# A change to a kernel

A Trainium2 kernel in raw Bass. Each change is traced through the code before it is run; then its result is given, and at the end why.

## The inputs

From the reference program:

~~~python
D_MODEL = 1024
BATCH = 1
SEQ = 512
DEPTH = 1
DEC_BATCH = 8
DEC_SEQ = 8
PAST_LEN = 4096
PAGE_SIZE = 128
D_MIX = D_MODEL
DN_HEADS = 4
DN_DK = 128
DN_DV = 128
DN_QK = DN_HEADS * DN_DK
DN_V = DN_HEADS * DN_DV
DN_CONV = 4
DN_CHUNK = 64
QKV_DIM = 2 * DN_QK + DN_V
SG_GROUPS = 4
SG_CH = (D_MIX - DN_V) // SG_GROUPS
SG_WIDTH = SG_GROUPS * SG_CH
SG_CHUNK = 128
P_IN = QKV_DIM + DN_V + 2 * DN_HEADS + 2 * SG_WIDTH
MEM_LEN = 256
MEM_HEADS = 4
MEM_HD = D_MODEL // MEM_HEADS
PEER_HEADS = 8
PEER_NKEYS = 128
PEER_NEXP = PEER_NKEYS * PEER_NKEYS
PEER_DKEY = 128
PEER_TOPK = 16
PEER_BLOCK = 128
EPS = 1e-6
kernel_name = 'hymba_deltanet_sgu_peer_step'
F32 = jnp.float32
~~~

The reference program's inputs, by name, type and shape:

~~~text
x_prompt: float32 [1, 512, 1024]
x_sample: float32 [8, 8, 1024]
state_delta: float32 [1, 8, 4, 128, 128]
state_conv: float32 [1, 8, 3, 1536]
cache_mem_k: float32 [1, 8, 256, 4, 256]
cache_mem_v: float32 [1, 8, 256, 4, 256]
mem_prompt: float32 [1, 256, 1024]
w_in: float32 [1, 1024, 3080]
conv_w: float32 [1, 4, 1536]
a_log: float32 [1, 4]
dt_bias: float32 [1, 4]
o_norm_g: float32 [1, 128]
sg_ln_g: float32 [1, 4, 128]
sg_ln_b: float32 [1, 4, 128]
sg_w: float32 [1, 4, 128, 128]
sg_b: float32 [1, 4, 128]
w_out: float32 [1, 1024, 1024]
norm_mix_g: float32 [1, 1024]
norm_mem_g: float32 [1, 1024]
mem_norm_g: float32 [1, 1024]
w_mq: float32 [1, 1024, 1024]
w_mk: float32 [1, 1024, 1024]
w_mv: float32 [1, 1024, 1024]
w_mo: float32 [1, 1024, 1024]
norm_ffn_g: float32 [1, 1024]
peer_wq: float32 [1, 1024, 1024]
peer_keys: float32 [1, 8, 2, 128, 64]
peer_u: float32 [1, 16384, 1024]
peer_v: float32 [1, 16384, 1024]
final_norm_g: float32 [1024]
~~~

## The kernel

This version passes the check below. Parts that the changes do not touch are left out, as marked.

~~~python
from contextlib import ExitStack
import numpy as np
import concourse.bass as bass
from concourse import mybir
F32 = mybir.dt.float32
F32R = mybir.dt.float32r
BF16 = mybir.dt.bfloat16
U32 = mybir.dt.uint32
ALU = mybir.AluOpType
ACT = mybir.ActivationFunctionType
AX = mybir.AxisListType.X
P = 128
D = 1024
KT = D // P
# ... lines 15 to 18 left out
NT = SEQ + NS
# ... lines 20 to 25 left out
NKEY = 128
PH = 8
TOPK = 16
# ... lines 29 to 31 left out
C_ID, C_INCL, C_STRICT, C_ONES, C_IOTA, C_LVL = 0, 128, 256, 384, 512, 640
# ... lines 33 to 40 left out
G_MIX, G_MEM, G_MEMKV, G_FFN, G_FINAL, G_O, G_N = 0, 8, 16, 24, 32, 40, 41
# ... lines 42 to 63 left out
def over(ap, axis, n):
    a = ap.unsqueeze(axis)
    shape = list(a.shape)
    shape[axis] = n
    return a.broadcast_to(shape)
def last(ap, n):
    return ap.broadcast_to(list(ap.shape)[:-1] + [n])
class Chain:
    def __init__(self, eng, sem):
        self.eng, self.sem, self.n = eng, sem, 0
    def after(self, ins):
        self.n += 1
        ins.then_inc(self.sem, 1)
        self.eng.wait_ge(self.sem, self.n)
# ... lines 78 to 80 left out
def norm_sums(pe, cst, sq, ps, n, squares, sums, bank=0):
# ... lines 82 to 87 left out
def norm_root(act, cst, ps, n, rstd, sums, roots, bank=0):
# ... lines 89 to 91 left out
def norm_scale(dve, chain, gains, g0, x, n, rstd, out, roots, normed, follow=None):
# ... lines 93 to 107 left out
WHOLE = [(0, 0, HALF), (1, HALF, HALF)]
class SplitTiles:
    def __init__(self, nc, ctx, sem, name, first=None):
        sb = lambda n, s, dt=F32: ctx.enter_context(nc.sbuf_tensor(name + n, s, dt))
        self.raw = sb("w_raw", [P, 3, KT, P])
        if first is None:
            hi, lo = sb("w_hi", [P, 2, KT, P], F32R), sb("w_lo", [P, 2, KT, P], F32R)
            self.hi, self.lo = [hi[:, 0], hi[:, 1]], [lo[:, 0], lo[:, 1]]
        else:
            self.hi, self.lo = ([nc.alloc_sbuf_tensor_at(name + n, [P, KT, P], F32R, offset=first + i * 4 * D)[:, :, :]]
                                for i, n in enumerate(("w_hi0", "w_lo0")))
        self.loaded = [sem(f"{name}w_loaded{i}") for i in range(3)]
        self.high, self.low, self.used = sem(name + "w_high"), sem(name + "w_low"), sem(name + "w_used")
    def second(self, nc, ctx, name):
# ... lines 122 to 138 left out
    def products(self, pe, m, ps, slot, xhi, xlo, chunks=WHOLE, parts=None):
# ... lines 140 to 148 left out
def split_input_high(act, x, xhi, ready, high):
    for k in range(KT):
        act.wait_ge(ready, k + 1)
        act.copy(xhi[:, k, :], x[:, k, 0:xhi.shape[2]]).then_inc(high, 1)
def split_input_low(dve, x, xhi, xlo, high, low, k):
    dve.wait_ge(high, k + 1)
    dve.tensor_tensor(xlo[:, k, :], x[:, k, 0:xhi.shape[2]], xhi[:, k, :].bitcast(F32), ALU.subtract
                      ).then_inc(low, 1)
def mixer_inputs(nc, io, sem, hT, cst, gains, rows, ps, cT, zT, vv, gate):
    with ExitStack() as ctx:
        def sb(name, shape, dt=F32):
            return ctx.enter_context(nc.sbuf_tensor("in_" + name, shape, dt))
# ... lines 161 to 172 left out
        tiles = SplitTiles(nc, ctx, sem, "in_")
        h_loaded, loaded = sem("in_h_loaded"), sem("in_loaded")
        squares, sums, roots, normed = sem("in_squares"), sem("in_sums"), sem("in_roots"), sem("in_normed")
        high, low = sem("in_high"), sem("in_low")
# ... lines 177 to 186 left out
        ITEMS = [("tile", 0), ("ab", 0)] + [("tile", m) for m in range(1, 13)]
# ... lines 188 to 193 left out
        place = {item: i for i, item in enumerate(ITEMS)}
# ... lines 195 to 198 left out
        def _(sp):
            for k in range(KT):
                sp.dma_start(hT[:, k, :], io["xT"][:, k, :]).then_inc(h_loaded, 16)
            sp.dma_start(cst[:, :], io["consts"]).then_inc(loaded, 16)
            sp.dma_start(gains[:, :], io["gains"]).then_inc(loaded, 16)
            sp.dma_start(wab[:, :, :], w_in[:, :, 2048:2056]).then_inc(loaded, 16)
            for m in range(3):
                tiles.load(sp, m, w_in[:, :, COLS[m]:COLS[m] + P])
            sp.dma_start(cw[:, :, :], io["conv_w"]).then_inc(loaded, 16)
            sp.dma_start(stc[:, :, :, :], io["state_conv"]).then_inc(loaded, 16)
            sp.dma_start(rows[:, :], io["rows"].partition_broadcast(P)).then_inc(loaded, 16)
# ... lines 210 to 222 left out
        def _(pe):
            pe.wait_ge(loaded, 96)
            norm_sums(pe, cst, nT, ps, NT, squares, sums)
            for i, (kind, x) in enumerate(ITEMS):
# ... lines 227 to 243 left out
                else:
                    pe.wait_ge(taken, place["tile", GV + 3] + 1)
# ... lines 246 to 250 left out
        def _(act):
# ... lines 252 to 254 left out
            act.wait_ge(loaded, 96)
# ... lines 256 to 265 left out
            for i, (kind, x) in enumerate(ITEMS):
                s = 2 * (i % 4)
                if kind == "tile":
                    if x + 1 < len(COLS):
                        tiles.split_high(act, x + 1)
                    act.wait_ge(tiles.used, x + 1)
# ... lines 272 to 274 left out
                if kind == "ab":
                    act.copy(gate[:, 0:4, :], ps[:, s, 0:32].rearrange("p (i c) -> p i c", c=8))
                    act.copy(gate[0:NS, 4, :], ps[0:NS, s, 32:40]).then_inc(taken, 1)
# ... lines 278 to 309 left out
        def _(dve):
# ... lines 311 to 315 left out
            dve.wait_ge(loaded, 96)
# ... lines 317 to 321 left out
            for m in range(QKV_TILES):
                dve.wait_ge(taken, place["tile", m] + 1)
# ... lines 324 to 346 left out
            for m in range(8):
                dve.wait_ge(taken, place["l2", m] + 1)
# ... lines 349 to 357 left out
            dve.tensor_reduce(st[:, 1, :], sqv, AX, ALU.add).then_inc(ln_vars, 1)
# ... lines 359 to 362 left out
            dve.tensor_tensor(vv[:, :, :], vv[:, :, :], over(rows[:, R_LNB:R_LNB + 512], 1, 5),
                              ALU.add).then_inc(ln_done, 1)
            dve.wait_ge(gate_exps, 1)
            dve.tensor_scalar(gw[:, 2, :], gw[:, 1, :], 1.0, None, ALU.add).then_inc(gate_ln_in, 1)
# ... lines 367 to 373 left out
def mixer_core(nc, io, sem, cst, gains, rows, ps, cT, zT, vv, gate, tiles, stored):
    NTILE = len(TILES)
    with ExitStack() as ctx:
        def sb(name, shape, dt=F32):
            return ctx.enter_context(nc.sbuf_tensor("dl_" + name, shape, dt))
# ... lines 379 to 393 left out
        X = sb("X", [P, 2, H, P])
# ... lines 395 to 405 left out
        loaded, wS_zero, wS_loaded, states = (sem("dl_loaded"), sem("dl_wS_zero"), sem("dl_wS_loaded"),
# ... lines 407 to 438 left out
        def _(sp):
            sp.dma_start(wT[:, :, :], io["sg_wT"].rearrange("g s t -> s g t")).then_inc(loaded, 16)
# ... lines 441 to 680 left out
        def _(act):
# ... lines 682 to 710 left out
            def take_values(i):
# ... lines 712 to 714 left out
                act.copy(vn[:, i % 2, :, :], ps[:, 1, 0:512].rearrange("p (h v) -> p h v", h=H)).then_inc(vn_ready, 1)
# ... lines 716 to 743 left out
            act.copy(vns, ps[0:NS, 4, 0:512].rearrange("p (h v) -> p h v", h=H)).then_inc(vns_ready, 1)
# ... lines 745 to 751 left out
            act.copy(cT[:, 8:12, SEQ:NT], ps[:, 5, 0:H * NS].rearrange("p (h n) -> p h n", h=H)).then_inc(os_out, 1)
# ... lines 753 to 760 left out
        def _(dve):
# ... lines 762 to 782 left out
            def products(i):
# ... lines 784 to 803 left out
            dve.wait_ge(loaded, 16)
# ... lines 805 to 808 left out
            for j, (l, i) in enumerate(STEPS):
# ... lines 810 to 821 left out
                dve.tensor_tensor(Em[0:n, i, :, 0:n], Em[0:n, i, :, 0:n], hn(4 + j % 2, n, n),
                                  ALU.subtract).then_inc(de_done, 1)
# ... lines 824 to 838 left out
            def remainder(i):
# ... lines 840 to 845 left out
                dve.tensor_tensor(R[:, :, :], bv[:, i], t3, ALU.subtract).then_inc(r_ready, 1)
# ... lines 847 to 858 left out
            def key_mask(h):
                if h >= 2:
                    dve.wait_ge(ks_done, h - 1)
                dve.tensor_tensor(km[:, h % 2], over(cT[:, 4 + h, SEQ:NT], 1, NB), colb, ALU.mult).then_inc(km_ready, 1)
            def sample_remainder():
# ... lines 864 to 867 left out
                dve.tensor_tensor(Rs, bv[0:NS, 4], t3, ALU.subtract).then_inc(rs_ready, 1)
# ... lines 869 to 911 left out
def mixer_output(nc, io, sem, hT, ps, cT, tiles, stored):
    with ExitStack() as ctx:
# ... lines 914 to 916 left out
        high, low, added = sem("ou_high"), sem("ou_low"), sem("ou_added")
# ... lines 918 to 929 left out
        def _(act):
            for k in range(KT):
                act.copy(ohi[:, k, :], cT[:, 8 + k, :]).then_inc(high, 1)
# ... lines 933 to 943 left out
        def _(dve):
            for k in range(KT):
                dve.wait_ge(high, k + 1)
                dve.tensor_tensor(olo[:, k, :], cT[:, 8 + k, :], ohi[:, k, :].bitcast(F32), ALU.subtract
                                  ).then_inc(low, 1)
            for m in range(KT):
                dve.wait_ge(tiles.used, m + 1)
                dve.tensor_tensor(in2(hT[:, m]), in2(hT[:, m]), pair(ps, m, NT), ALU.add).then_inc(added, 1)
def memory_attention(nc, io, sem, hT, cst, gains, ps):
# ... lines 953 to 956 left out
    RING = 7
    LAST = len(TILES) - 1
    with ExitStack() as ctx:
        def sb(name, shape, dt=F32):
            return ctx.enter_context(nc.sbuf_tensor("at_" + name, shape, dt))
# ... lines 962 to 978 left out
        tiles = SplitTiles(nc, ctx, sem, "at_")
# ... lines 980 to 984 left out
        high, low = sem("at_high"), sem("at_low")
# ... lines 986 to 988 left out
        scores, maxed, exped, scaled = sem("at_scores"), sem("at_maxed"), sem("at_exped"), sem("at_scaled")
# ... lines 990 to 996 left out
        def _(sp):
            def load_tile(m):
                tiles.load(sp, m, weights[m // KT][:, :, (m % KT) * P:(m % KT + 1) * P])
            def load_cache(i):
# ... lines 1001 to 1006 left out
                if i < NB:
                    dst, src = slots[i % RING], io["cacheT"][i]
                else:
                    dst = slots[i % RING].rearrange("p k m -> p (k m)").rearrange("p (m d) -> p m d", m=2)
                    src = io["cache_v"][i - NB]
                sp.dma_start(dst, src).then_inc(cache_loaded[i % RING], 16)
# ... lines 1013 to 1034 left out
        def _(pe):
# ... lines 1036 to 1062 left out
            def score(i):
# ... lines 1064 to 1066 left out
                if i < LAST:
# ... lines 1068 to 1071 left out
                    mm.then_inc(scores, 1)
# ... lines 1073 to 1134 left out
        def _(act):
# ... lines 1136 to 1142 left out
            for m in range(QUERY):
                tiles.split_high(act, m + 2)
                act.wait_ge(tiles.used, m + 1)
                if m < MEMORY:
                    dst = mkT if m < KT else mvT
                    act.copy(dst[:, m % KT], ps[:, m % 4, 0:MEM]).then_inc(taken, 1)
                else:
                    act.copy(in2(qT[:, m - MEMORY]), pair(ps, m, NT)).then_inc(taken, 1)
                if m < KT:
                    act.activation(qT[:, m, :], hT[:, m, :], ACT.Square).then_inc(squares, 1)
                elif m < MEMORY:
                    if m == KT:
                        norm_root(act, cst, ps, NT, rstd, sums, roots, 4)
                    elif KT + 2 <= m < KT + 6:
                        for k in range(2 * (m - KT - 2), 2 * (m - KT - 1)):
                            act.wait_ge(normed, k + 1)
                            act.copy(nhi[:, k, :], qT[:, k, :]).then_inc(high, 1)
# ... lines 1160 to 1166 left out
            def mix_high(i):
                t0, n = TILES[i]
                bank = 4 if i < LAST else 6
                if i == LAST:
                    act.wait_ge(cache_used, 2 * NB)
                    act.copy(mixed_s.rearrange("p (a n) -> p a n", a=2), ps[0:NS, 4:6, :]).then_inc(sample_out, 1)
# ... lines 1173 to 1193 left out
        def _(dve):
# ... lines 1195 to 1203 left out
            dve.wait_ge(tiles.used, MEMORY)
# ... lines 1205 to 1208 left out
            def mask(b, src):
                dve.tensor_tensor(qm[:, b % 2], src, over(colb[:, b], 1, KT), ALU.mult).then_inc(qm_ready, 1)
            def mix_low(i):
# ... lines 1212 to 1215 left out
                dve.tensor_tensor(view(nlo), ps[:, bank:bank + 2, :].rearrange("p a (j n) -> p a j n", j=4)[:, :, :, 0:n],
                                  view(nhi).bitcast(F32), ALU.subtract).then_inc(mixed_low, 1)
# ... lines 1218 to 1220 left out
            for i in range(len(TILES) + 2):
# ... lines 1222 to 1225 left out
                if i < len(TILES):
                    n = TILES[i][1]
                    s = small[0:n, i % 2]
                    if i < LAST:
                        dve.wait_ge(scores, i + 1)
# ... lines 1231 to 1248 left out
            for m in range(KT):
                dve.wait_ge(tiles.used, QUERY + m + 1)
                dve.tensor_tensor(in2(hT[:, m]), in2(hT[:, m]), pair(ps, m, NT), ALU.add).then_inc(added, 1)
ND = 384
DT = ND // P
# ... lines 1254 to 1256 left out
PICKS = PH * TOPK
# ... lines 1258 to 1260 left out
class Gather:
    FIXED = 5
    SLOTS = 7
    def __init__(self, nc, ctx, sem, hT):
        sb = lambda n, s, dt=F32: ctx.enter_context(nc.sbuf_tensor("ga_" + n, s, dt))
        self.ring = sb("ring", [P, self.FIXED, 2 * D])
        h_flat = hT[:, :, :].rearrange("p k n -> p (k n)")
        self.slots = [self.ring[:, i] for i in range(self.FIXED)] + \
                     [h_flat[:, i * 2 * D:(i + 1) * 2 * D] for i in range(self.SLOTS - self.FIXED)]
        self.flat = self.ring[:, :, :].rearrange("p a b -> p (a b)")
        self.x = sb("x", [P, 2, D])
        self.idx = sb("idx", [P, NPICK], U32)
        self.gate = sb("gate", [P, NPICK])
        self.dot = sb("dot", [P, NPICK])
        self.act = sb("act", [P, NPICK])
        self.weight = sb("weight", [P, NPICK])
        self.landed = [sem(f"ga_landed{i}") for i in range(self.SLOTS)]
        self.dots, self.gelus, self.weights, self.summed = (sem("ga_dots"), sem("ga_gelus"), sem("ga_weights"),
                                                            sem("ga_summed"))
# ... lines 1280 to 1293 left out
    def weigh(self, act, n):
        act.wait_ge(self.dots, n + 1)
        act.activation(self.act[:, n:n + 1], self.dot[:, n:n + 1], ACT.Gelu_apprx_tanh).then_inc(self.gelus, 1)
        act.wait_ge(self.gelus, n + 1)
        act.activation(self.weight[:, n:n + 1], self.act[:, n:n + 1], ACT.Copy,
                       scale=self.gate[:, n:n + 1]).then_inc(self.weights, 1)
    def add(self, dve, n, acc):
# ... lines 1301 to 1312 left out
class Found:
    def __init__(self, nc, ctx, sem):
        place = ctx.enter_context(nc.sbuf_tensor("found", [P, 2, 16 * DT + 24, TOPK], F32))
        self.place = place[:, :, :, :].rearrange("p q r a -> p (q r a)")
        self.best = place[:, 0]
        self.where = place[:, 1].bitcast(U32)
        self.idle = ctx.enter_context(nc.sbuf_tensor("found_idle", [P, 2], F32))
        self.seq, self.done = sem("found_seq"), 0
    def after(self, dve, ins):
        self.done += 1
        ins.then_inc(self.seq, 1)
        dve.wait_ge(self.seq, self.done)
        dve.tensor_copy(self.idle[:, 0:1], self.idle[:, 1:2])
    def stage(self, dve, scores, pairs, between=None):
# ... lines 1327 to 1341 left out
        for r in rows:
            ins = dve.max(best[:, r, 8:16], scores[:, r, :])
        self.after(dve, ins)
        if between:
            between(2)
# ... lines 1347 to 1353 stand in the diff
        nT, qT = (gather.flat[:, i * KT * NT:(i + 1) * KT * NT].rearrange("p (k n) -> p k n", k=KT) for i in range(2))
        ghi = sb("ghi", [P, KT, NG], F32R)
        glo = sb("glo", [P, KT, NG], F32R)
        nS = sb("nS", [P, KT, P])
        qS = gather.x[:, 1, :].rearrange("p (h t) -> p h t", h=PH)
        rstd = gather.x[:, 0, 0:NT]
        tiles = SplitTiles(nc, ctx, sem, "ps_")
        kbd = sb("kbd", [P, PH, 2 * NKEY])
        squares, sums, roots, normed = sem("ps_squares"), sem("ps_sums"), sem("ps_roots"), sem("ps_normed")
        taken, low, g_high, g_low = sem("ps_taken"), sem("ps_low"), sem("ps_g_high"), sem("ps_g_low")
        keys_zero, keys_loaded = sem("ps_keys_zero"), sem("ps_keys_loaded")
        score_mm, score_out, high, dve_seq = (sem("ps_score_mm"), sem("ps_score_out"), sem("ps_high"),
# ... lines 1366 to 1372 left out
        def _(sp):
            w = io["peer_wq"].rearrange("(k p) c -> p k c", p=P)
            for m in range(KT):
                tiles.load(sp, m, w[:, :, m * P:(m + 1) * P])
                if m == 3:
                    sp.wait_ge(keys_zero, 1)
# ... lines 1379 to 1384 stand in the diff
            pool.memset(kbd[:, :, :], 0.0).then_inc(keys_zero, 1)
# ... lines 1386 to 1391 stand in the diff
            def products(m):
                if m >= 2:
                    pe.wait_ge(taken, m - 1)
                pe.wait_ge(tiles.low, m + 1)
                for k in range(KT):
                    if m == 0:
                        pe.wait_ge(low, k + 1)
# ... lines 1399 to 1404 left out
                mm.then_inc(tiles.used, 1)
# ... lines 1406 to 1423 left out
            pe.wait_ge(score_out, PH)
# ... lines 1425 to 1435 left out
        def _(act):
# ... lines 1437 to 1440 left out
            for k in range(KT):
                act.wait_ge(normed, k + 1)
                act.copy(xhi[:, k, :], nT[:, k, 0:ND]).then_inc(high, 1)
                act.copy(ghi[:, k, :], nT[:, k, X0:NT]).then_inc(g_high, 1)
# ... lines 1445 to 1453 left out
            for m in range(KT):
                if m + 2 < KT:
                    tiles.split_high(act, m + 2)
                act.wait_ge(tiles.used, m + 1)
                act.copy(qT[:, m, 0:X0], ps[:, 2 * (m % 2), 0:X0])
                s = NS * (m // 4)
                act.copy(qS[:, m, s:s + NS], ps[:, 2 * (m % 2) + 1, NG - NS:NG])
                act.copy(qT[:, m, X0:NT], ps[:, 2 * (m % 2) + 1, 0:NG]).then_inc(taken, 1)
# ... lines 1462 to 1467 stand in the diff
        @block.vector
        def _(dve):
            chain = Chain(dve, dve_seq)
            def lows(k):
                dve.wait_ge(high, k + 1)
                dve.tensor_tensor(xlo[:, k, :], nT[:, k, 0:ND], xhi[:, k, :].bitcast(F32), ALU.subtract
                                  ).then_inc(low, 1)
# ... lines 1475 to 1493 left out
def pick_step(n):
    if n < EARLY - 2:
        return FIRST_PICK + 11 * n // 9
    if n < EARLY:
        return FIRST_SPREAD - 1
# ... lines 1499 to 1504 stand in the diff
        self.w = flat[:, 0:8 * ND].rearrange("p (s b t) -> p s b t", s=2, b=4)
        self.g = flat[:, 8 * ND:16 * ND].rearrange("p (s k b t) -> p s k b t", s=2, k=ND // 32, b=4)
        self.v = flat[:, 16 * ND:16 * ND + 2 * D].rearrange("p (e d) -> p e d", e=2)
        self.w_loaded = [sem(f"po_w_loaded{i}") for i in range(2)]
# ... lines 1509 to 1522 stand in the diff
            return ctx.enter_context(nc.sbuf_tensor("ex_" + name, shape, dt))
        u = sb("u", [P, 3, KT, P])
        uhi = sb("uhi", [P, 3, KT, P], F32R)
        ulo = sb("ulo", [P, 3, KT, P], F32R)
        h = sb("h", [P, 2, 2, ND])
# ... lines 1528 to 1539 stand in the diff
        s_flat = scores[:, :, :].rearrange("p c k -> p (c k)")
        spread = [s_flat[:, i * 32 * P:(i + 1) * 32 * P].rearrange("p (e t) -> p e t", t=32) for i in range(2)]
        l_flat = s_flat[:, 16 * DT * P:16 * (DT + 1) * P]
# ... lines 1543 to 1550 stand in the diff
        turned, turned_out = sem("ex_turned"), sem("ex_turned_out")
        hots, scaled, spread_mm, spread_out = (sem("ex_hots"), sem("ex_scaled"), sem("ex_spread_mm"),
                                               sem("ex_spread_out"))
        spread_stored = [sem(f"ex_spread_stored{i}") for i in range(2)]
        ident = cst[:, C_ID:C_ID + P]
# ... lines 1556 to 1563 stand in the diff
                        sp.wait_ge(low, j)
# ... lines 1565 to 1574 stand in the diff
                pool.wait_ge(high, j + 1)
                if j >= 3:
                    pool.wait_ge(products, j - 2)
                pool.tensor_tensor(ulo[:, j % 3], u[:, j % 3], uhi[:, j % 3].bitcast(F32), ALU.subtract
                                   ).then_inc(low, 1)
            at = {}
            for n in range(LOOP_PICKS + 4):
# ... lines 1582 to 1588 stand in the diff
                if 0 < x < QUADS // PER_STEP:
                    pool.wait_ge(hots, PER_STEP * (x + 1))
                if 0 < x <= QUADS // PER_STEP:
                    rest(j + 1)
                if j + 2 < NKEY and not 0 <= x < QUADS // PER_STEP:
                    rest(j + 2)
                for n in at.get(j, []):
                    if n == 0:
                        pool.wait_ge(chosen, 1)
                    elif n == PICKS:
                        pool.wait_ge(chosen, 2)
                    gather.fetch(pool, io, n)
        @block.scalar
        def _(act):
            def first(j):
                act.wait_ge(u_loaded[j % 3], 16 * (j // 3 + 1))
                if j >= 3:
                    act.wait_ge(products, j - 2)
                act.copy(uhi[:, j % 3], u[:, j % 3]).then_inc(high, 1)
# ... lines 1608 to 1613 left out
            def evict(q):
                g = q // NG_QUADS
                act.wait_ge(spread_mm, q + 1)
                if q % NG_QUADS == 0 and g >= 2:
                    act.wait_ge(spread_stored[g % 2], 16 * (g // 2))
                c = 4 * (q % NG_QUADS)
                act.copy(spread[g % 2][:, :, c:c + 4], ps[:, 2 + q % 2, :].rearrange("p (t e) -> p e t", t=4)
                         ).then_inc(spread_out, 1)
# ... lines 1622 to 1640 stand in the diff
                if j == FIRST_PICK - 2:
                    act.wait_ge(dropped, 1)
                    act.activation(gather.gate[:, :], gather.gate[:, :], ACT.Exp).then_inc(exps, 1)
                if j == FIRST_SPREAD - 2:
                    act.wait_ge(dropped, 2)
                    act.activation(drops[:, :], drops[:, :], ACT.Exp).then_inc(exps, 1)
# ... lines 1647 to 1649 left out
                for x in range(PER_STEP):
# ... lines 1651 to 1655 left out
                    if q > 0 and q % NG_QUADS == 0 and q <= QUADS:
                        g = q // NG_QUADS - 1
                        act.wait_ge(spread_out, q)
                        act.dma_start(io["gates"][g], spread[g % 2]).then_inc(spread_stored[g % 2], 16)
# ... lines 1660 to 1662 left out
        def _(pe):
# ... lines 1664 to 1671 left out
            for j in range(NKEY):
# ... lines 1673 to 1681 left out
                pe.wait_ge(low, j + 1)
                if j >= 2:
                    pe.wait_ge(gelus, j - 1)
                for k in range(KT):
# ... lines 1686 to 1688 left out
                    if k == KT - 1:
                        mm.then_inc(products, 1)
                    x = PER_STEP * (j - FIRST_SPREAD) + k // 2
                    if k in (1, 3, 5) and 0 <= x < QUADS:
                        quad(x)
        @block.vector
# ... lines 1695 to 1701 stand in the diff
                ins.then_inc(seq, 1)
                dve.wait_ge(seq, done)
                if search:
                    dve.tensor_copy(idle[:, 0:1], idle[:, 1:2])
            iota = cst[:, C_IOTA:C_IOTA + P]
            x3 = bank_pair(ps, 4)
            acc = bank_pair(ps, 6)
            def pick(n):
                gather.product(dve, n, x3)
                if n >= 2:
                    gather.add(dve, n - 2, acc)
            def select(row, nh, drop, out, between):
# ... lines 1714 to 1723 stand in the diff
                    ins = dve.max(top[:, c, 0:8], cand[:, c, :])
                after(ins, True)
                for c in range(nh):
                    ins = dve.max_index(topi[:, c, 0:8], top[:, c, 0:8], cand[:, c, :])
                after(ins, True)
                for c in range(nh):
# ... lines 1730 to 1752 left out
                dve.tensor_copy(wheref[:, 0:nh], found.where[:, row:row + 2 * nh, :].rearrange("p (h q) a -> p h q a", q=2))
                eq = l_flat[:, 0:nj * TOPK].rearrange("p (j a) -> p j a", a=TOPK)
                e4 = eq.rearrange("p (h j) a -> p h j a", h=nh)
                for q in range(2):
# ... lines 1757 to 1770 stand in the diff
            select(16 * DT, PH, heads(gather.gate[:, 0:PICKS]), gpick, nothing)
            list_rows(0, PICKS)
            dve.wait_ge(chosen, 1)
            select(SAMPLE, PH // 2, heads(gather.gate[:, PICKS:NPICK]), gpick, nothing)
            list_rows(PICKS, SPICKS)
            dve.tensor_copy(idle[:, 0:1], idle[:, 1:2]).then_inc(dropped, 1)
            def norm_gates(d, nh, out, k):
# ... lines 1778 to 1780 left out
                dve.tensor_tensor(out, d, last(total[:, 1, 0:nh].unsqueeze(2), TOPK), ALU.mult).then_inc(gated, 1)
            at = [0]
            def two_picks(i):
                for n in range(at[0], min(at[0] + 2, EARLY - 2)):
                    pick(n)
                at[0] = min(at[0] + 2, EARLY - 2)
            found.stage(dve, scores, [16 * t + 2 * h for t in range(2) for h in range(FOUND_HEADS, PH)])
            g = heads(gather.gate[:, :])
            norm_gates(g, NPICK // TOPK, g, 1)
            two_picks(0)
# ... lines 1791 to 1797 stand in the diff
            dve.wait_ge(exps, 2)
            d3 = heads(drops[:, :])
            after(dve.tensor_reduce(total[:, 0, :], d3, AX, ALU.add))
            after(dve.reciprocal(total[:, 1, :], total[:, 0, :]))
            dve.tensor_tensor(picks[:, :, 2, :].rearrange("p i (h a) -> p i h a", a=TOPK),
                              d3.rearrange("p (i h) a -> p i h a", h=PH),
# ... lines 1804 to 1812 left out
            for q in range(QUADS):
# ... lines 1814 to 1817 left out
                dve.tensor_tensor(hot[q % 3][:, 1], over(iota, 1, 4), last(pickT[:, 1, 4 * q:4 * q + 4].unsqueeze(2), P),
                                  ALU.is_equal).then_inc(hots, 1)
                if q % PER_STEP == PER_STEP - 1:
                    pick(EARLY + q // PER_STEP)
            for n in range(LOOP_PICKS - LATE, LOOP_PICKS):
# ... lines 1823 to 1828 stand in the diff
    with ExitStack() as ctx:
        def sb(name, shape, dt=F32):
            return ctx.enter_context(nc.sbuf_tensor("po_" + name, shape, dt))
        v_late = sb("v", [P, 2, D])
        v_pairs = [first.v, v_late]
# ... lines 1834 to 1840 stand in the diff
        acc_s, gain = found.place[:, 0:D], found.place[:, D:2 * D]
        y3 = sb("y3", [P, D])
# ... lines 1843 to 1850 stand in the diff
        ident = cst[:, C_ID:C_ID + P]
        block = ctx.enter_context(nc.Block())
        v_dram = io["peer_v"].rearrange("(p e) d -> p e d", p=P)
        TAIL = NPICK - LOOP_PICKS
        pick_of = [None] * NKEY
# ... lines 1856 to 1862 left out
        size_of = lambda i: NS if i == 4 else P
        @block.sync
        def _(sp):
# ... lines 1866 to 1885 stand in the diff
                    sp.dma_start(gain[:, :], io["final_g"].partition_broadcast(P)).then_inc(gain_loaded, 16)
                if e % 2 == 0 and e + 4 < NKEY:
                    load_v(e + 4)
                if e % 4 == 0 and e // 4 + 2 < GROUPS:
                    load_w(e // 4 + 2)
# ... lines 1891 to 1896 left out
        def _(pool):
            pool.wait_ge(v_high, 1)
            for n in range(LOOP_PICKS + 4, NPICK):
                gather.fetch(pool, io, n)
        def root(act, i):
            n = size_of(i)
            if i == 0:
                act.wait_ge(gather.summed, PICKS)
# ... lines 1905 to 1909 left out
            act.activation(stat[0:n, 1, i:i + 1], stat[0:n, 0, i:i + 1], ACT.Sqrt, bias=cst[0:n, C_EPS:C_EPS + 1],
                           scale=1.0 / D).then_inc(roots, 1)
        @block.scalar
        def _(act):
            def high(e):
                act.wait_ge(v_loaded[e // 2 % 2], 16 * (e // 4 + 1))
                if e >= 4:
# ... lines 1917 to 1928 stand in the diff
                if e + 3 < NKEY:
                    high(e + 3)
                if e % 4 == 1 and e // 4 + 1 < GROUPS:
                    first_w(e // 4 + 1)
# ... lines 1933 to 1937 left out
                root(act, i)
        @block.tensor
        def _(pe):
# ... lines 1941 to 1947 stand in the diff
                            mm = pe.matmul(ps[:, 2 * t + a, :], x[:, s, e % 4, t * P:(t + 1) * P],
                                           y[:, e % 4, a * 512:(a + 1) * 512], start=(e == 0 and n == 0),
                                           stop=(e == NKEY - 1 and n == 2), skip_group_check=True)
                    if e == NKEY - 1:
                        mm.then_inc(whole, 1)
                if e < NKEY - 1:
                    mm.then_inc(products, 1)
# ... lines 1955 to 1960 left out
            pe.wait_ge(gather.summed, NPICK)
            pe.wait_ge(normed, 1)
            for a in range(2):
                pe.matmul(ps[0:NS, 6 + a, :], cst[:, C_FOLD:C_FOLD + NS], acc_s[:, a * 512:(a + 1) * 512],
                          start=True, stop=False, skip_group_check=True)
                for k in range(4):
                    mm = pe.matmul(ps[0:NS, 6 + a, k * P:(k + 1) * P], hC[:, 4 * a + k, ND:HC], ident,
                                   start=False, stop=True, skip_group_check=True)
            mm.then_inc(whole, 1)
        @block.vector
# ... lines 1971 to 1982 stand in the diff
                dve.wait_ge(v_high, e + 1)
                dve.tensor_tensor(vlo[:, e % 4], v(e), vhi[:, e % 4].bitcast(F32), ALU.subtract
                                  ).then_inc(v_low, 1)
            def target(n):
                return bank_pair(ps, 6) if n < PICKS else acc_s[:, :]
            def scale(i):
                n = size_of(i)
                dve.wait_ge(roots, i + 1)
                dve.reciprocal(stat[0:n, 2, i:i + 1], stat[0:n, 1, i:i + 1]).then_inc(inverse, 1)
# ... lines 1992 to 2002 stand in the diff
                if e + 3 < NKEY:
                    rest(e + 3)
                if e % 4 == 2 and e // 4 + 1 < GROUPS:
                    rest_w(e // 4 + 1)
# ... lines 2007 to 2018 left out
def build(nc, io):
    with ExitStack() as ctx:
        def sb(name, shape, dt=F32):
            return ctx.enter_context(nc.sbuf_tensor(name, shape, dt))
        held = []
        def sem(name):
            held.append(nc.alloc_semaphore(name=name))
            return held[-1]
# ... lines 2027 to 2030 left out
        ps = ctx.enter_context(nc.psum_tensor("ps", [P, 8, 512], F32))
        hT = sb("hT", [P, KT, NT])
        cst = sb("cst", [P, C_N])
        gains = sb("gains", [P, G_N])
        with ExitStack() as mixer:
# ... lines 2036 to 2041 left out
            mixer_inputs(nc, io, sem, hT, cst, gains, rows, ps, cT, zT, vv, gate)
            tiles = SplitTiles(nc, mixer, sem, "ou_", v_place)
            stored = sem("dl_stored")
            mixer_core(nc, io, sem, cst, gains, rows, ps, cT, zT, vv, gate, tiles, stored)
            mixer_output(nc, io, sem, hT, ps, cT, tiles, stored)
        free_semaphores()
        memory_attention(nc, io, sem, hT, cst, gains, ps)
        free_semaphores()
        with ExitStack() as peer:
            gather = Gather(nc, peer, sem, hT)
            found = Found(nc, peer, sem)
            scores = peer.enter_context(nc.sbuf_tensor("scores", [P, 16 * DT + 24, NKEY], F32))
            with ExitStack() as dense:
# ... lines 2055 to 2062 stand in the diff
    return np.ascontiguousarray(a.T.reshape(-1, P, a.shape[0]).transpose(1, 0, 2))
def token_major(a):
    return np.ascontiguousarray(a.transpose(2, 1, 0).reshape(a.shape[2], -1))
# ... lines 2066 to 2097 left out
def make(nc, x):
    arrays = layouts(x)
    io = {n: nc.dram_tensor("in_" + n, list(a.shape), F32, kind="ExternalInput").ap() for n, a in arrays.items()}
    io |= {n: nc.dram_tensor("out_" + n, list(s), F32, kind="ExternalOutput").ap() for n, s in OUTPUTS.items()}
    io["acts"] = nc.dram_tensor("acts", [NKEY // 4, P, 4, ND], F32, kind="Internal").ap()
    io["gates"] = nc.dram_tensor("gates", [ND // 32, P, P, 32], F32, kind="Internal").ap()
# ... lines 2104 to 2126 left out
~~~

## The check

Each version is built for the chip and then run in the instruction-level simulator with its race detector on. The run must end, and the outputs must be finite and agree with the reference within bounds. A version can fail by a data race, a semaphore race, a deadlock, NaN or inf, wrong values, a read of memory that it has not written, or a refusal by the build. The simulator fills memory that was never written with NaN and refuses most reads of bytes that still belong to an earlier tile.

## Change 1, to the kernel above

~~~diff
--- before.py
+++ after.py
@@ -1347,7 +1347,7 @@
         for r in rows:
             ins = dve.max_index(where[:, r, 8:16], best[:, r, 8:16], scores[:, r, :])
         self.after(dve, ins)
-def peer_scores(nc, io, sem, hT, cst, gains, ps, xhi, xlo, scores, gather, found):
+def peer_scores(nc, io, sem, hT, cst, gains, ps, xhi, xlo, scores, gather, found, early):
     with ExitStack() as ctx:
         def sb(name, shape, dt=F32):
             return ctx.enter_context(nc.sbuf_tensor("ps_" + name, shape, dt))
@@ -1379,6 +1379,9 @@
                     sp.dma_start(kbd[0:64, :, 0:NKEY], io["keysT"][0:64]).then_inc(keys_loaded, 16)
                     sp.dma_start(kbd[64:P, :, NKEY:2 * NKEY], io["keysT"][64:P]).then_inc(keys_loaded, 16)
             sp.dma_start(io["saved"], hT[:, :, :]).then_inc(saved, 16)
+            sp.wait_ge(tiles.used, KT)
+            for j in range(2):
+                sp.dma_start(early.u[:, j], io["uT"][j]).then_inc(early.loaded[j], 16)
             sp.wait_ge(saved, 16)
         @block.gpsimd
         def _(pool):
@@ -1386,6 +1389,9 @@
             pool.memset(qS[:, :, :], 0.0).then_inc(q_zero, 1)
             for m in range(KT):
                 tiles.split_low(pool, m)
+            pool.wait_ge(early.high, 1)
+            pool.tensor_tensor(early.ulo[:, :, :], early.u[:, 0], early.uhi[:, :, :].bitcast(F32), ALU.subtract
+                               ).then_inc(early.low, 1)
         @block.tensor
         def _(pe):
             norm_sums(pe, cst, nT, ps, NT, squares, sums)
@@ -1462,6 +1468,8 @@
                 if m:
                     take_scores(m - 1)
             take_scores(PH - 1)
+            act.wait_ge(early.loaded[0], 16)
+            act.copy(early.uhi[:, :, :], early.u[:, 0]).then_inc(early.high, 1)
             for i in range(2):
                 act.wait_ge(turned, i + 1)
                 act.copy(gather.x[:, i, :], bank_pair(ps, 4 + 2 * i)).then_inc(turned_out, 1)
@@ -1499,6 +1507,15 @@
     if n < LOOP_PICKS - LATE:
         return FIRST_SPREAD + n - EARLY
     return FIRST_SPREAD + QUADS // PER_STEP + 9 * (n - LOOP_PICKS + LATE) // 8
+class FirstU:
+    def __init__(self, nc, sem):
+        place = -(-nc.sbuf_base // 32) * 32
+        at = lambda n, s, dt, o: nc.alloc_sbuf_tensor_at("ex_first_" + n, s, dt, offset=place + o)
+        self.u = at("u", [P, 2, KT, P], F32, 0)
+        self.uhi = at("uhi", [P, KT, P], F32R, 12 * D)
+        self.ulo = at("ulo", [P, KT, P], F32R, 24 * D)
+        self.loaded = [sem(f"ex_u_loaded{i}") for i in range(3)]
+        self.high, self.low = sem("ex_high"), sem("ex_low")
 class Firsts:
     def __init__(self, sem, scores):
         flat = scores[:, :, :].rearrange("p c k -> p (c k)")
@@ -1509,14 +1526,19 @@
         self.g_loaded = [sem(f"po_g_loaded{i}") for i in range(2)]
         self.v_loaded = [sem(f"po_v_loaded{i}") for i in range(2)]
         self.h_stored = [sem(f"ex_h_stored{i}") for i in range(2)]
-    def load_w(self, sp, io, q):
+        self.weighted = sem("po_weighted")
+    def load_w(self, sp, io, i):
         for c in range(2):
-            sp.wait_ge(self.h_stored[c], 16 * (q + 1))
-        sp.dma_start(self.w[:, q % 2], io["acts"][q]).then_inc(self.w_loaded[q % 2], 16)
-    def load_g(self, sp, io, q):
-        sp.dma_start(self.g[:, q % 2], io["gates"].rearrange("k p e t -> p k e t")[:, :, 4 * q:4 * q + 4, :]
-                     ).then_inc(self.g_loaded[q % 2], 16)
-def peer_experts(nc, io, sem, cst, ps, xhi, xlo, scores, gather, found, output):
+            sp.wait_ge(self.h_stored[c], 16 * i)
+        sp.dma_start(self.w[:, i % 2], io["acts"][i - 1]).then_inc(self.w_loaded[i % 2], 16)
+    def load_g(self, sp, io, i):
+        q = (i - 1) % (NKEY // 4)
+        sp.dma_start(self.g[:, i % 2], io["gates"].rearrange("k p e t -> p k e t")[:, :, 4 * q:4 * q + 4, :]
+                     ).then_inc(self.g_loaded[i % 2], 16)
+    def weigh(self, dve, s, b0, b1):
+        x = self.w[:, s, b0:b1].rearrange("p b (k t) -> p b k t", t=32)
+        return dve.tensor_tensor(x, x, self.g[:, s, :, b0:b1].rearrange("p k b t -> p b k t"), ALU.mult)
+def peer_experts(nc, io, sem, cst, ps, xhi, xlo, scores, gather, found, output, early):
     NG_QUADS = 8
     with ExitStack() as ctx:
         def sb(name, shape, dt=F32):
@@ -1528,12 +1550,13 @@
         top = sb("top", [P, PH, TOPK])
         topi = sb("topi", [P, PH, TOPK], U32)
         code = sb("code", [P, 3, PICKS], U32)
-        power = sb("power", [P, 2, PICKS], U32)
+        power = ps[:, 3, 2 * PICKS:4 * PICKS].bitcast(U32).rearrange("p (q j) -> p q j", q=2)
+        second = ps[:, 3, 0:PICKS].rearrange("p (h a) -> p h a", a=TOPK)
         wheref = ps[:, 3, 0:PH * 2 * TOPK].rearrange("p (h q a) -> p h q a", q=2, a=TOPK)
-        digits = ps[:, 2, 0:TOPK + 1]
+        digits = cst[:, C_IOTA:C_IOTA + TOPK + 1]
         picks = sb("picks", [P, DT, 3, PICKS])
         drops = sb("drops", [P, DT * PICKS])
-        gpick = sb("gpick", [P, 2, PICKS])
+        gpick = [ps[:, 2, 0:PICKS], sb("gpick", [P, PICKS])[:, :]]
         total = sb("total", [P, 2, DT * PH])
         pickT = sb("pickT", [P, 3, ND])
         idle = sb("idle", [P, 2])
@@ -1543,8 +1566,8 @@
         cand = l_flat[:, 0:PH * SLOTS].rearrange("p (h c) -> p h c", h=PH)
         quads = [found.place[:, 0:1024], found.place[:, 1024:2048], s_flat[:, 64 * P:72 * P]]
         hot = [x.rearrange("p (i t k) -> p i t k", i=2, t=4) for x in quads]
-        u_loaded = [sem(f"ex_u_loaded{i}") for i in range(3)]
-        high, low, products, gelus = sem("ex_high"), sem("ex_low"), sem("ex_products"), sem("ex_gelus")
+        u_loaded, high, low = early.loaded, early.high, early.low
+        products, gelus = sem("ex_products"), sem("ex_gelus")
         h_stored = output.h_stored
         seq, chosen, dropped, exps, gated = (sem("ex_seq"), sem("ex_chosen"), sem("ex_dropped"), sem("ex_exps"),
                                              sem("ex_gated"))
@@ -1556,8 +1579,6 @@
         block = ctx.enter_context(nc.Block())
         @block.sync
         def _(sp):
-            for j in range(2):
-                sp.dma_start(u[:, j], io["uT"][j]).then_inc(u_loaded[j], 16)
             for j in range(NKEY):
                 if j + 2 < NKEY:
                     if j >= 1:
@@ -1565,10 +1586,11 @@
                     sp.dma_start(u[:, (j + 2) % 3], io["uT"][j + 2]).then_inc(u_loaded[(j + 2) % 3], 16)
             for c in range(2):
                 sp.wait_ge(spread_stored[c], 16 * (ND // 64))
-            output.load_w(sp, io, 0)
             output.load_g(sp, io, 0)
-            sp.dma_start(output.v[:, :, :], io["peer_v"].rearrange("(p e) d -> p e d", p=P)[:, 0:2, :]
+            sp.dma_start(output.v[:, :, :], io["peer_v"].rearrange("(p e) d -> p e d", p=P)[:, NKEY - 4:NKEY - 2, :]
                          ).then_inc(output.v_loaded[0], 16)
+            output.load_w(sp, io, 1)
+            output.load_g(sp, io, 1)
         @block.gpsimd
         def _(pool):
             def rest(j):
@@ -1582,7 +1604,6 @@
                 before = n - gather.SLOTS
                 step = 8 if before < 0 else pick_step(min(before + 2, LOOP_PICKS - 1)) + 1
                 at.setdefault(min(step, NKEY), []).append(n)
-            rest(0)
             rest(1)
             for j in range(NKEY + 1):
                 x = j - FIRST_SPREAD
@@ -1622,19 +1643,21 @@
             at = {}
             for n in range(LOOP_PICKS):
                 at.setdefault(pick_step(n), []).append(n)
-            first(0)
             first(1)
             for j in range(NKEY + 1):
                 if j >= 1:
                     act.wait_ge(products, j)
                     c = (j - 1) // 2 % 2
-                    if (j - 1) % 2 == 0 and j - 1 >= 4:
+                    if j - 1 == NKEY - 4:
+                        for i in range(2):
+                            act.wait_ge(spread_stored[i], 16 * (ND // 64))
+                    elif (j - 1) % 2 == 0 and 4 <= j - 1 < NKEY - 4:
                         act.wait_ge(h_stored[c], 16 * ((j - 1) // 4))
-                    act.activation(h[:, c, (j - 1) % 2], ps[:, (j - 1) % 2, 0:ND], ACT.Gelu_apprx_tanh
-                                   ).then_inc(gelus, 1)
+                    dst = h[:, c, (j - 1) % 2] if j - 1 < NKEY - 4 else output.w[:, 0, j - 1 - NKEY + 4]
+                    act.activation(dst, ps[:, (j - 1) % 2, 0:ND], ACT.Gelu_apprx_tanh).then_inc(gelus, 1)
                 if j + 2 < NKEY:
                     first(j + 2)
-                if j % 2 == 0 and j:
+                if j % 2 == 0 and 0 < j <= NKEY - 4:
                     act.wait_ge(gelus, j)
                     c = (j // 2 - 1) % 2
                     act.dma_start(io["acts"][(j - 2) // 4, :, 2 * c:2 * c + 2, :], h[:, c]).then_inc(h_stored[c], 16)
@@ -1695,7 +1718,6 @@
         def _(dve):
             done = 0
             dve.memset(idle[:, :], 0.0)
-            dve.tensor_copy(digits, cst[:, C_IOTA:C_IOTA + TOPK + 1])
             def after(ins, search=False):
                 nonlocal done
                 done += 1
@@ -1714,10 +1736,11 @@
                 nj = nh * TOPK
                 b4 = found.best[:, row:row + 2 * nh, :].rearrange("p (h q) a -> p h q a", q=2)
                 dve.memset(cand[:, 0:nh, 65:SLOTS], LOWEST)
+                after(dve.tensor_copy(second[:, 0:nh], b4[:, :, 1]))
                 for a0, na, nb, c0 in ((0, 1, 16, 0), (1, 2, 8, 16), (3, 4, 4, 32), (7, 8, 2, 48), (15, 1, 1, 64)):
                     ins = dve.tensor_tensor(cand[:, 0:nh, c0:c0 + na * nb].rearrange("p h (a b) -> p h a b", a=na),
                                             last(b4[:, :, 0, a0:a0 + na].unsqueeze(3), nb),
-                                            over(b4[:, :, 1, 0:nb], 2, na), ALU.add)
+                                            over(second[:, 0:nh, 0:nb], 2, na), ALU.add)
                 after(ins)
                 between(3)
                 for c in range(nh):
@@ -1757,14 +1780,14 @@
                     after(dve.tensor_tensor(eq, last(p2[:, q].bitcast(F32).unsqueeze(2), TOPK),
                                             over(digits[:, 1 - q:1 - q + TOPK], 1, nj), ALU.is_equal))
                     after(dve.tensor_tensor(e4, e4, over(wheref[:, 0:nh, q, :], 2, TOPK), ALU.mult))
-                    after(dve.tensor_reduce(out[:, q, 0:nj], eq, AX, ALU.add))
+                    after(dve.tensor_reduce(out[q][:, 0:nj], eq, AX, ALU.add))
                     between(6 + q)
             def nothing(i):
                 return None
             heads = lambda ap: ap.rearrange("p (h a) -> p h a", a=TOPK)
             def list_rows(c0, n):
-                dve.scalar_tensor_tensor(out=gather.idx[:, c0:c0 + n], in0=gpick[:, 0, 0:n], scalar=float(NKEY),
-                                         in1=gpick[:, 1, 0:n], op0=ALU.mult, op1=ALU.add).then_inc(chosen, 1)
+                dve.scalar_tensor_tensor(out=gather.idx[:, c0:c0 + n], in0=gpick[0][:, 0:n], scalar=float(NKEY),
+                                         in1=gpick[1][:, 0:n], op0=ALU.mult, op1=ALU.add).then_inc(chosen, 1)
             SAMPLE = 16 * (DT + 1)
             found.stage(dve, scores, [16 * DT + 2 * h for h in range(FOUND_HEADS, PH)] +
                         [SAMPLE + 2 * (h - 4) for h in range(FOUND_HEADS, PH)])
@@ -1791,7 +1814,7 @@
             for t in range(DT):
                 if t == 2:
                     found.stage(dve, scores, [16 * t + 2 * h for h in range(PH)], two_picks)
-                select(16 * t, PH, heads(drops[:, t * PICKS:(t + 1) * PICKS]), picks[:, t], two_picks)
+                select(16 * t, PH, heads(drops[:, t * PICKS:(t + 1) * PICKS]), [picks[:, t, q, :] for q in range(2)], two_picks)
             for n in range(at[0], EARLY - 2):
                 pick(n)
             dve.tensor_copy(idle[:, 0:1], idle[:, 1:2]).then_inc(dropped, 1)
@@ -1823,6 +1846,9 @@
                 pick(n)
             for n in range(LOOP_PICKS - 2, LOOP_PICKS):
                 gather.add(dve, n, acc)
+            dve.wait_ge(output.g_loaded[0], 16)
+            dve.wait_ge(gelus, NKEY - 1)
+            output.weigh(dve, 0, 0, 3).then_inc(output.weighted, 1)
 def peer_output(nc, io, sem, cst, ps, scores, gather, found, first):
     GROUPS = NKEY // 4
     HC = ND + NS
@@ -1834,7 +1860,7 @@
         v = lambda e: v_pairs[e // 2 % 2][:, e % 2]
         vhi = sb("vhi", [P, 4, D], F32R)
         vlo = sb("vlo", [P, 4, D], F32R)
-        w, g_sb = first.w, first.g
+        w = first.w
         whi = sb("whi", [P, 2, 4, ND], F32R)
         hC = sb("hC", [P, KT, HC])
         wlo = sb("wlo", [P, 2, 4, ND], F32R)
@@ -1843,8 +1869,8 @@
         stat = sb("stat", [P, 3, 5])
         v_loaded, hg_loaded, gg_loaded = first.v_loaded, first.w_loaded, first.g_loaded
         h_loaded, gain_loaded = sem("po_h_loaded"), sem("po_gain_loaded")
-        v_high, v_low, weighted, w_high, w_low = (sem("po_v_high"), sem("po_v_low"), sem("po_weighted"),
-                                                  sem("po_w_high"), sem("po_w_low"))
+        weighted = first.weighted
+        v_high, v_low, w_high, w_low = sem("po_v_high"), sem("po_v_low"), sem("po_w_high"), sem("po_w_low")
         products, whole = sem("po_products"), sem("po_whole")
         squares, roots, inverse, normed, stored = (sem("po_squares"), sem("po_roots"), sem("po_inverse"),
                                                    sem("po_normed"), sem("po_stored"))
@@ -1866,20 +1892,20 @@
             def load_v(m):
                 if m >= 4:
                     sp.wait_ge(v_low, m - 2)
-                sp.dma_start(v_pairs[m // 2 % 2][:, :, :], v_dram[:, m:m + 2, :]).then_inc(v_loaded[m // 2 % 2], 16)
+                c = (m - 4) % NKEY
+                sp.dma_start(v_pairs[m // 2 % 2][:, :, :], v_dram[:, c:c + 2, :]).then_inc(v_loaded[m // 2 % 2], 16)
             def load_w(q):
                 if q >= 2:
-                    sp.wait_ge(w_low, q - 1)
+                    sp.wait_ge(w_low, q + 2)
                 first.load_w(sp, io, q)
                 first.load_g(sp, io, q)
             load_v(2)
-            load_w(1)
             for e in range(NKEY):
-                if e == 1:
+                if e == 5:
                     for c in range(2):
-                        sp.wait_ge(first.h_stored[c], 16 * (NKEY // 4))
-                if e in (1, 3, 5, 7):
-                    k = e - 1
+                        sp.wait_ge(first.h_stored[c], 16 * (NKEY // 4 - 1))
+                if e in (5, 7, 9, 11):
+                    k = e - 5
                     sp.dma_start(hC[:, k:k + 2, 0:ND], io["saved"][:, k:k + 2, 0:ND]).then_inc(h_loaded, 16)
                     sp.dma_start(hC[:, k:k + 2, ND:HC], io["saved"][:, k:k + 2, SEQ:NT]).then_inc(h_loaded, 16)
                 if e == 19:
@@ -1917,12 +1943,14 @@
                     act.wait_ge(products, e - 3)
                 act.copy(vhi[:, e % 4], v(e)).then_inc(v_high, 1)
             def first_w(q):
-                act.wait_ge(weighted, q + 1)
+                act.wait_ge(weighted, q + 2)
                 if q >= 2:
                     act.wait_ge(products, 4 * q - 4)
                 act.copy(whi[:, q % 2], w[:, q % 2]).then_inc(w_high, 1)
             high(0)
-            first_w(0)
+            for b in range(4):
+                act.wait_ge(weighted, 1 if b < 3 else 2)
+                act.copy(whi[:, 0, b], w[:, 0, b]).then_inc(w_high, 1)
             high(1)
             high(2)
             for e in range(NKEY):
@@ -1941,7 +1969,7 @@
             for e in range(NKEY):
                 s = e // 4 % 2
                 pe.wait_ge(v_low, e + 1)
-                pe.wait_ge(w_low, e // 4 + 1)
+                pe.wait_ge(w_low, e + 1 if e < 4 else e // 4 + 4)
                 for t in range(DT):
                     for n, (x, y) in enumerate(((whi, vhi), (whi, vlo), (wlo, vhi))):
                         for a in range(2):
@@ -1971,12 +1999,11 @@
         def _(dve):
             def weigh(q):
                 s = q % 2
-                dve.wait_ge(hg_loaded[s], 16 * (q // 2 + 1))
+                dve.wait_ge(hg_loaded[s], 16 * (q // 2 + s))
                 dve.wait_ge(gg_loaded[s], 16 * (q // 2 + 1))
-                x = w[:, s].rearrange("p b (k t) -> p b k t", t=32)
-                dve.tensor_tensor(x, x, g_sb[:, s].rearrange("p k b t -> p b k t"), ALU.mult).then_inc(weighted, 1)
+                first.weigh(dve, s, 0, 4).then_inc(weighted, 1)
             def rest_w(q):
-                dve.wait_ge(w_high, q + 1)
+                dve.wait_ge(w_high, q + 4)
                 dve.tensor_tensor(wlo[:, q % 2], w[:, q % 2], whi[:, q % 2].bitcast(F32), ALU.subtract
                                   ).then_inc(w_low, 1)
             def rest(e):
@@ -1992,11 +2019,13 @@
                 dve.wait_ge(inverse, i + 1)
                 dve.scalar_tensor_tensor(out=out_of(i)[0:n, :], in0=src_of(i)[0:n, :], scalar=stat[0:n, 2, i:i + 1],
                                          in1=gain[0:n, :], op0=ALU.mult, op1=ALU.mult).then_inc(normed, 1)
-            weigh(0)
+            first.weigh(dve, 0, 3, 4).then_inc(weighted, 1)
             rest(0)
-            rest_w(0)
-            rest(1)
-            rest(2)
+            for b in range(4):
+                dve.wait_ge(w_high, b + 1)
+                dve.tensor_tensor(wlo[:, 0, b], w[:, 0, b], whi[:, 0, b].bitcast(F32), ALU.subtract).then_inc(w_low, 1)
+                if b in (1, 2):
+                    rest(b)
             for e in range(NKEY):
                 if e % 4 == 0 and e // 4 + 1 < GROUPS:
                     weigh(e // 4 + 1)
@@ -2055,8 +2084,9 @@
                 xhi = dense.enter_context(nc.sbuf_tensor("xhi", [P, KT, ND], F32R))
                 xlo = dense.enter_context(nc.sbuf_tensor("xlo", [P, KT, ND], F32R))
                 first = Firsts(sem, scores)
-                peer_scores(nc, io, sem, hT, cst, gains, ps, xhi, xlo, scores, gather, found)
-                peer_experts(nc, io, sem, cst, ps, xhi, xlo, scores, gather, found, first)
+                early = FirstU(nc, sem)
+                peer_scores(nc, io, sem, hT, cst, gains, ps, xhi, xlo, scores, gather, found, early)
+                peer_experts(nc, io, sem, cst, ps, xhi, xlo, scores, gather, found, first, early)
             peer_output(nc, io, sem, cst, ps, scores, gather, found, first)
 def feature_major(a):
     a = np.asarray(a)
~~~

### Trace

1. Hunks in order.
- `peer_scores` takes `early`. SP loads `early.u[:, 0:2]` after `tiles.used` reaches 8, Pool writes `early.ulo`, ACT writes `early.uhi`.
- `FirstU` places three tensors at the rounded `nc.sbuf_base` plus 0, 12·D and 24·D bytes, and owns `u_loaded`, `high`, `low`.
- `Firsts` gains `weighted`, re-indexed `load_w`/`load_g`, and `weigh`.
- `peer_experts`: `power`, `second` and `gpick[0]` go to PSUM banks 3, 3 and 2, and `digits` to `cst`. The first loads, `first(0)` and `rest(0)` go. The last four gelus write `output.w[:, 0]`, and stores stop at j=124. SP's tail loads change, and DVE weighs three slices.
- `peer_output`: expert order rotated by four. Counts of `w_low`, `w_high`, `weighted`, `w_loaded` and `h_stored` shift, and the first group is split per slice.

2. Does `FirstU` match the later `ex_` tensors? `ex_u` is [P,3,KT,P], 12288 bytes = 12·D, then `uhi` at 12·D and `ulo` at 24·D. `early.u` covers slots 0 and 1 (8192 bytes), and the one-slot `early.uhi` and `early.ulo` cover slot 0. These are the first three allocations after the same base, with sizes that are multiples of 32. The bytes agree.

3. What does `peer_scores` keep there? Its order is `ghi`, `glo`, `nS`, `w_raw`, `w_hi`, `w_lo`, `kbd`. NG's definition is left out. If NG is 256, `ghi` is 0..8192, `glo` 8192..16384, `nS` 16384..20480 and `w_raw` 20480..32768. Then `early.u` lies on `ghi`, `early.uhi` (12288..16384) on `glo`, and `early.ulo` (24576..28672) on raw slot 1. `nS` is clear of all three. A smaller NG of 192 would put `nS` under `uhi`. The separate names X0 and ND argue against that, but no printed line settles it.

4. Are those bytes free in time? PE's last `mm.then_inc(tiles.used, 1)` follows every query product, and each product follows `tiles.low`, hence both splits of the raw tile. SP's `wait_ge(tiles.used, KT)` precedes the loads. ACT waits for `early.loaded[0]` 16, and Pool for `early.high` 1. The chain orders each overwrite after its last old reader.

5. Do the counts carry over? ACT and Pool start with high=1 and low=1. `first(1)` waits `u_loaded[1]` 16, which slot 1's load gives even if it lands after the block, and makes high 2. `rest(1)` waits `high` 2 and makes low 2. PE at j=0 waits `low` 1. SP at j=1 waits `low` 1 before reusing slot 0. The last, j=125, waits `low` 125. All consistent.

6. PSUM in `select`. The Trainium skill's PSUM page says a Vector instruction may take at most one tensor input from PSUM and reads the second as zeros. The cand addition takes `b4[:, :, 0]` from SBUF and `second` from PSUM. `list_rows` takes `gpick[0]` from PSUM and `gpick[1]` from SBUF. The `is_equal` takes `p2` and `digits`; `digits` is now in `cst`, so even a `p2` in PSUM is the only such input. `eq` times `wheref` has one. The lines that fill `power` and define `p2` are left out. U32 writes are 4 bytes wide.

7. Overlaps in bank 3: `second` is 0..128, `wheref` 0..256, `power` 256..512. `second`'s last read ends at `after(ins)` before `between(3)`, and `wheref` is filled later. The next `second` follows the `after` on the final reduce. PE products use banks 0 and 1, gather x3 and acc use 4 to 7, and quads use 2 and 3 only after the selections. `gpick[0]` is rewritten by the second select after `dve.wait_ge(chosen, 1)`. Nothing collides.

8. Gelus into `output.w[:, 0]`. In floats, `w` is 0..3072, `g` 3072..6144, `v` 6144..8192; `spread[0]` is 0..4096 and `spread[1]` 4096..8192. ACT at j=125 waits both `spread_stored` for 96, which is six stores each of the 12 groups. Could ACT wait for a store it has yet to issue? The last store comes at about FIRST_SPREAD + QUADS/PER_STEP, and `pick_step` puts all LATE picks after it inside the loop, so it is well before 125. FIRST_SPREAD itself is left out. No cycle appears.

9. `h` stores: even j from 2 to 124 gives 62, so 31 per half. j=124 stores experts 122 and 123 into acts[30]. Reuse waits at j-1=4 want 16 and at 122 want 480; both exist. `load_w(31)` waits 496 = 16·31, exactly the total. The hC guard also wants 16·31. `ex_h` lies 61440..67584 from the freed `xhi` base, within `hC` at 53248..67584 if HC is 448. The guard at e=5 therefore still covers the outstanding stores.

10. Last DVE lines in experts: `g_loaded[0]` 16 comes from `load_g(0)`, q = -1 % 32 = 31, experts 124..127. `gelus` 127 means experts 0 to 126 are done, so b=0..2 are written. `weigh(0,0,3)` touches only those while ACT may write b=3. SP's path to that load waits on `low` and spread stores, not on this DVE instruction. Slice 3 is weighed in the next block, after ACT's body has ended.

11. Rotation. Position 0 uses expert 124. `output.v` holds 124 and 125; `load_v(2)` gives (2-4)%128=126, `load_v(4)` gives 0 and `load_v(126)` gives 122. `load_w(i)` reads acts[i-1] and `load_g(i)` group i-1. Weights and values pair throughout, and only the order of summing changes.

12. Output counts. `w_low` is 4 after group 0, then 4+q. `load_w(2)` waits 4, `load_w(31)` waits 33 = 4+29, both the needed predecessor. PE waits 1..4 for e=0..3, 5 at e=4, and 35 at e=127. `w_high` for `rest_w(1)` is 5, `weighted` for `first_w(1)` is 3. `w_loaded` for q=1,2,3 wants 16, 16, 32: slot 0 receives its first DMA at i=2, so q=2 at 16 is right. `g_loaded` wants 16, 32, 32, and slot 0 had i=0 already.

13. Startup deadlock? DVE raises weighted to 2, then `rest(0)` waits `v_high` 1. ACT does `high(0)`, four slice copies (weighted 1,1,1,2), then `high(1)` and `high(2)`. DVE's b=1 then waits for `v_high` 2, and ACT's copies need nothing further from DVE. SP's `load_v(4)` needs `v_low` 2, and `load_w(2)` needs `w_low` 4. Everything advances.

14. Weighing. The riskiest new access is `early.u` and its splits over live `peer_scores` storage. It is closed by `sp.wait_ge(tiles.used, KT)` and the two semaphores after it. What stays open is the unprinted NG and the unprinted lines using `power`. No printed line shows a fault, so the forecast is a pass.

Verdict before the run: it passes the check (chance of passing: 84 in 100).

### Result

The version read memory that it had not written, or went out of bounds.

~~~text
RuntimeError: Attempt to read data for sbuf tensor ex_uhi (id: 93) accessed memory that's potentially conflicting with
  - ex_first_uhi_6359 (line 1513, 
~~~

## Trying a fix

The message refuses a read through `ex_uhi` (its id 93) because the bytes still belong to `ex_first_uhi_6359`; line 1513 is the `at` lambda in `FirstU`, and the text is cut there. Change 1 writes slot 0 through `early.uhi`, but `peer_experts` allocates another `uhi` at the same place and PE's products at j=0 read it with no write through that name. Step 2 compared addresses only. `ex_first_ulo` against `ex_ulo` slot 0, and `ex_first_u` against `ex_u` slots 0 and 1, have the same slip: `first(1)` and `rest(1)` read `u[:, 1]`. A repair has to give writer and reader one tensor. `FirstU` can own all three slots, the experts can use those handles, and one reservation of 36·D bytes keeps `h` and later tensors off them.

~~~diff
--- before.py
+++ after.py
@@ -1391,5 +1391,5 @@
                 tiles.split_low(pool, m)
             pool.wait_ge(early.high, 1)
-            pool.tensor_tensor(early.ulo[:, :, :], early.u[:, 0], early.uhi[:, :, :].bitcast(F32), ALU.subtract
+            pool.tensor_tensor(early.ulo[:, 0], early.u[:, 0], early.uhi[:, 0].bitcast(F32), ALU.subtract
                                ).then_inc(early.low, 1)
         @block.tensor
@@ -1470,5 +1470,5 @@
             take_scores(PH - 1)
             act.wait_ge(early.loaded[0], 16)
-            act.copy(early.uhi[:, :, :], early.u[:, 0]).then_inc(early.high, 1)
+            act.copy(early.uhi[:, 0], early.u[:, 0]).then_inc(early.high, 1)
             for i in range(2):
                 act.wait_ge(turned, i + 1)
@@ -1512,7 +1512,7 @@
         place = -(-nc.sbuf_base // 32) * 32
         at = lambda n, s, dt, o: nc.alloc_sbuf_tensor_at("ex_first_" + n, s, dt, offset=place + o)
-        self.u = at("u", [P, 2, KT, P], F32, 0)
-        self.uhi = at("uhi", [P, KT, P], F32R, 12 * D)
-        self.ulo = at("ulo", [P, KT, P], F32R, 24 * D)
+        self.u = at("u", [P, 3, KT, P], F32, 0)
+        self.uhi = at("uhi", [P, 3, KT, P], F32R, 12 * D)
+        self.ulo = at("ulo", [P, 3, KT, P], F32R, 24 * D)
         self.loaded = [sem(f"ex_u_loaded{i}") for i in range(3)]
         self.high, self.low = sem("ex_high"), sem("ex_low")
@@ -1544,7 +1544,6 @@
         def sb(name, shape, dt=F32):
             return ctx.enter_context(nc.sbuf_tensor("ex_" + name, shape, dt))
-        u = sb("u", [P, 3, KT, P])
-        uhi = sb("uhi", [P, 3, KT, P], F32R)
-        ulo = sb("ulo", [P, 3, KT, P], F32R)
+        sb("u_room", [P, 9, KT, P])
+        u, uhi, ulo = early.u, early.uhi, early.ulo
         h = sb("h", [P, 2, 2, ND])
         top = sb("top", [P, PH, TOPK])
~~~

Each u slot and both its splits are now written and read through one tensor, while the reserved 9·4·D bytes equal the three old allocations, so later addresses stay. The wider `early.uhi` likely spans `nS`, but only slot 0 is written in `peer_scores`; a check by whole tensor rather than by byte would refuse that. The unused reservation and the later blocks, which the first fault kept from being fully run, are the remaining risks. Chance of passing: 80 in 100.

The patched version passed the check.

The run confirms that one tensor for writer and reader satisfies the check; it was not run on a chip. Bytes and order stay as they were, so the patch only quiets the check and gives up no overlap. "`ex_u` slots 0 and 1" is too wide: slot 0 is reloaded as `u[:, (j + 2) % 3]` at j=1 before `first(3)` reads it. "PE's products at j=0 read it" guesses at left-out lines.

## Why change 1 failed

The rule comes from the check's text and the message: most reads of bytes that still belong to an earlier tensor are refused, this one among them. Before the change the block's own loads, `first(0)` and `rest(0)` wrote those slots under the "ex_" names. By the code's arithmetic the bytes and semaphores already agreed, so a chip would likely read the right values (not run); only the checker objects.

The trace in hindsight. The forecast of a pass was wrong. Step 2 stopped at "The bytes agree" and so assumed that equal addresses make two tensors one. Step 5 followed high and low across the block boundary but never asked under which name slot 0 was written. Step 14 named the early tensors the riskiest access, but only for lying over live `peer_scores` storage, and closed it with semaphores, which order accesses but do not transfer ownership. Its statement that no printed line shows a fault was false.

The printed code showed it: "ex_first_" with `alloc_sbuf_tensor_at`, against `nc.sbuf_tensor("ex_" + name, ...)`. The removed `first(0)` and `rest(0)` had made the only writes of slot 0 of "ex_uhi" and "ex_ulo" under those names before its first reads, and the removed load of slot 1 the only such write of "ex_u" slot 1 before `first(1)`. The counts in steps 5, 9, 11 and 12 hold on recount. The patched version keeps them.

To carry over. When a change moves a tensor's first writes into an earlier phase through a second allocation at the same offset, check for each slot that the first read uses the handle that was written; matching bytes and semaphores do not satisfy this simulator's ownership check.
